# Finer-grained load and split of the first weight quarter at start-up, and a shorter last normalisation step

A Trainium2 kernel in raw Bass, reviewed for correctness before it was run.

## The reference

~~~python
import jax, jax.numpy as jnp
from jax import lax
import numpy as np
D_MODEL = 1024
BATCH = 1
SEQ = 512
DEPTH = 2
N_HEADS = 16
N_KV_HEADS = 2
HEAD_DIM = 64
GROUP = N_HEADS // N_KV_HEADS
ROT_DIM = HEAD_DIM // 4
ROPE_THETA = 500000.0
WINDOW = 128
BLOCK = 128
CONV_CH = D_MODEL // 2
CONV_WIDTH = 31
D_FF = -(-(8 * D_MODEL) // (3 * 256)) * 256
EPS = 1e-6
Q_W = N_HEADS * HEAD_DIM
KV_W = N_KV_HEADS * HEAD_DIM
IN_W = Q_W + 2 * KV_W + 2 * CONV_CH + 2 * D_MODEL
SPLITS = tuple(int(s) for s in np.cumsum([Q_W, KV_W, KV_W, CONV_CH, CONV_CH, D_MODEL])[:])
def rmsnorm(x, g):
    xf = x.astype(jnp.float32)
    y = xf * lax.rsqrt(jnp.mean(xf * xf, axis=-1, keepdims=True) + EPS)
    return (y * g.astype(jnp.float32)).astype(x.dtype)
def layernorm(x, g, b):
    xf = x.astype(jnp.float32)
    mu = jnp.mean(xf, axis=-1, keepdims=True)
    var = jnp.mean(jnp.square(xf - mu), axis=-1, keepdims=True)
    y = (xf - mu) * lax.rsqrt(var + EPS)
    return (y * g.astype(jnp.float32) + b.astype(jnp.float32)).astype(x.dtype)
def rope_tables(seq):
    inv_freq = ROPE_THETA ** (-jnp.arange(0, ROT_DIM, 2, dtype=jnp.float32) / ROT_DIM)
    ang = jnp.arange(seq, dtype=jnp.float32)[:, None] * inv_freq[None, :]
    return jnp.cos(ang), jnp.sin(ang)
def partial_rope(x, cos, sin):
    half = ROT_DIM // 2
    c = cos[None, :, None, :].astype(x.dtype)
    s = sin[None, :, None, :].astype(x.dtype)
    x1, x2, xp = x[..., :half], x[..., half:ROT_DIM], x[..., ROT_DIM:]
    return jnp.concatenate([x1 * c - x2 * s, x2 * c + x1 * s, xp], axis=-1)
def sliding_window_attention(q, k, v, sinks):
    B, T = q.shape[0], q.shape[1]
    nb = T // BLOCK
    qb = q.reshape(B, nb, BLOCK, N_KV_HEADS, GROUP, HEAD_DIM)
    def band(t):
        tp = jnp.pad(t, ((0, 0), (BLOCK, 0), (0, 0), (0, 0)))
        tp = tp.reshape(B, nb + 1, BLOCK, N_KV_HEADS, HEAD_DIM)
        return jnp.concatenate([tp[:, :-1], tp[:, 1:]], axis=2)
    kb, vb = band(k), band(v)
    scale = HEAD_DIM ** -0.5
    s = jnp.einsum('bnqkgd,bnskd->bnkgqs', qb, kb,
                   preferred_element_type=jnp.float32) * scale
    qi = jnp.arange(BLOCK)[:, None]
    sj = jnp.arange(2 * BLOCK)[None, :]
    rel = qi + BLOCK - sj
    kpos = jnp.arange(nb)[:, None, None] * BLOCK - BLOCK + sj
    mask = (rel >= 0) & (rel < WINDOW) & (kpos >= 0)
    s = jnp.where(mask[None, :, None, None], s, -jnp.inf)
    sink = sinks.astype(jnp.float32).reshape(N_KV_HEADS, GROUP)[None, None, :, :, None, None]
    m = jnp.maximum(jnp.max(s, axis=-1, keepdims=True), sink)
    p = jnp.exp(s - m)
    p = p / (jnp.sum(p, axis=-1, keepdims=True) + jnp.exp(sink - m))
    o = jnp.einsum('bnkgqs,bnskd->bnqkgd', p.astype(v.dtype), vb)
    return o.reshape(B, T, N_HEADS * HEAD_DIM)
def conformer_conv(u, ug, w_dw, b_dw, ln_g, ln_b, w_pw):
    a = u * jax.nn.sigmoid(ug)
    y = lax.conv_general_dilated(
        a, w_dw[:, None, :].astype(a.dtype), window_strides=(1,),
        padding=[(CONV_WIDTH - 1, 0)],
        dimension_numbers=('NWC', 'WIO', 'NWC'),
        feature_group_count=CONV_CH) + b_dw.astype(a.dtype)
    y = layernorm(y, ln_g, ln_b)
    y = jax.nn.silu(y)
    return jnp.einsum('btc,cd->btd', y, w_pw)
def first_inputs(seed: int = 0) -> dict:
    key = jax.random.key(seed)
    ks = jax.random.split(key, 16)
    f32 = jnp.float32
    def nrm(k, shape, scale):
        return jax.random.normal(k, shape, f32) * scale
    return {
        "x": nrm(ks[0], (BATCH, SEQ, D_MODEL), 1.0),
        "norm_mix": 1.0 + nrm(ks[1], (DEPTH, D_MODEL), 0.02),
        "w_in": nrm(ks[2], (DEPTH, D_MODEL, IN_W), D_MODEL ** -0.5),
        "q_norm": 1.0 + nrm(ks[3], (DEPTH, HEAD_DIM), 0.02),
        "k_norm": 1.0 + nrm(ks[4], (DEPTH, HEAD_DIM), 0.02),
        "sinks": nrm(ks[5], (DEPTH, N_HEADS), 0.5),
        "conv_w": nrm(ks[6], (DEPTH, CONV_WIDTH, CONV_CH), CONV_WIDTH ** -0.5),
        "conv_b": nrm(ks[7], (DEPTH, CONV_CH), 0.02),
        "conv_ln_g": 1.0 + nrm(ks[8], (DEPTH, CONV_CH), 0.02),
        "conv_ln_b": nrm(ks[9], (DEPTH, CONV_CH), 0.02),
        "w_conv_out": nrm(ks[10], (DEPTH, CONV_CH, D_MODEL), CONV_CH ** -0.5),
        "w_out": nrm(ks[11], (DEPTH, D_MODEL, D_MODEL), D_MODEL ** -0.5),
        "norm_ffn": 1.0 + nrm(ks[12], (DEPTH, D_MODEL), 0.02),
        "w_gate_up": nrm(ks[13], (DEPTH, D_MODEL, 2 * D_FF), D_MODEL ** -0.5),
        "w_down": nrm(ks[14], (DEPTH, D_FF, D_MODEL), D_FF ** -0.5),
    }
def first_block(x, norm_mix, w_in, q_norm, k_norm, sinks, conv_w, conv_b, conv_ln_g,
              conv_ln_b, w_conv_out, w_out, norm_ffn, w_gate_up, w_down):
    B, T = x.shape[0], x.shape[1]
    cos, sin = rope_tables(T)
    for l in range(DEPTH):
        h = rmsnorm(x, norm_mix[l])
        proj = jnp.einsum('btd,de->bte', h, w_in[l])
        q, k, v, u, ug, ga, gb = jnp.split(proj, SPLITS, axis=-1)
        q = q.reshape(B, T, N_HEADS, HEAD_DIM)
        k = k.reshape(B, T, N_KV_HEADS, HEAD_DIM)
        v = v.reshape(B, T, N_KV_HEADS, HEAD_DIM)
        q = partial_rope(rmsnorm(q, q_norm[l]), cos, sin)
        k = partial_rope(rmsnorm(k, k_norm[l]), cos, sin)
        a_out = sliding_window_attention(q, k, v, sinks[l])
        c_out = conformer_conv(u, ug, conv_w[l], conv_b[l], conv_ln_g[l],
                               conv_ln_b[l], w_conv_out[l])
        merged = jax.nn.sigmoid(ga) * a_out + jax.nn.sigmoid(gb) * c_out
        x = x + jnp.einsum('btd,de->bte', merged, w_out[l])
        h2 = rmsnorm(x, norm_ffn[l])
        gu = jnp.einsum('btd,df->btf', h2, w_gate_up[l])
        g, up = jnp.split(gu, 2, axis=-1)
        x = x + jnp.einsum('btf,fd->btd', jax.nn.silu(g) * up, w_down[l])
    return x
DEPTH_2 = 1
CHUNK = 128
RET_HEADS = 4
RET_DK = 128
RET_DV = 256
RET_QK_W = RET_HEADS * RET_DK
RET_V_W = RET_HEADS * RET_DV
SGU_GROUPS = 4
SGU_W = 1024
SGU_GW = SGU_W // SGU_GROUPS
D_FF_2 = 2816
CONV_W = 3
ROPE_BASE = 10000.0
IN_SPLITS = (RET_QK_W, RET_QK_W, RET_V_W, RET_V_W, SGU_W, SGU_W, D_MODEL, D_MODEL)
IN_W_2 = sum(IN_SPLITS)
def _rmsnorm(x, g):
    xf = x.astype(jnp.float32)
    y = xf * lax.rsqrt(jnp.mean(xf * xf, axis=-1, keepdims=True) + EPS)
    return (y * g.astype(jnp.float32)).astype(x.dtype)
def _layernorm(x, g=None, b=None):
    xf = x.astype(jnp.float32)
    mu = jnp.mean(xf, axis=-1, keepdims=True)
    var = jnp.mean(jnp.square(xf - mu), axis=-1, keepdims=True)
    y = (xf - mu) * lax.rsqrt(var + EPS)
    if g is not None:
        y = y * g.astype(jnp.float32) + b.astype(jnp.float32)
    return y.astype(x.dtype)
def _rotary(t):
    S, d = t.shape[1], t.shape[-1]
    half = d // 2
    inv_freq = 1.0 / (ROPE_BASE ** (jnp.arange(half, dtype=jnp.float32) / half))
    ang = jnp.arange(S, dtype=jnp.float32)[:, None] * inv_freq[None, :]
    cos = jnp.cos(ang)[None, :, None, :].astype(t.dtype)
    sin = jnp.sin(ang)[None, :, None, :].astype(t.dtype)
    t1, t2 = t[..., :half], t[..., half:]
    return jnp.concatenate([t1 * cos - t2 * sin, t1 * sin + t2 * cos], axis=-1)
def _to_chunks(t):
    B, S, H, d = t.shape
    return t.reshape(B, S // CHUNK, CHUNK, H, d).transpose(0, 3, 1, 2, 4)
def _from_chunks(t):
    B, H, N, C, d = t.shape
    return t.transpose(0, 2, 3, 1, 4).reshape(B, N * C, H, d)
def _retention_one_direction(q, k, v, log_gamma, strict):
    dt = q.dtype
    idx = jnp.arange(CHUNK, dtype=jnp.float32)
    diff = idx[:, None] - idx[None, :]
    mask = (diff > 0) if strict else (diff >= 0)
    lg = log_gamma[:, None, None]
    dmat = jnp.where(mask[None], jnp.exp(jnp.where(mask, diff, 0.0)[None] * lg), 0.0)
    s = jnp.einsum('bhncd,bhnmd->bhncm', q, k) * dmat[None, :, None].astype(dt)
    intra = jnp.einsum('bhncm,bhnme->bhnce', s, v)
    zeta = jnp.exp((CHUNK - 1.0 - idx)[None, :] * log_gamma[:, None]).astype(dt)
    xi = jnp.exp((idx + 1.0)[None, :] * log_gamma[:, None]).astype(dt)
    decay_c = jnp.exp(CHUNK * log_gamma).astype(dt)[None, :, None, None]
    kv = jnp.einsum('bhnmd,bhnme->nbhde', k, v * zeta[None, :, None, :, None])
    def step(state, kv_n):
        return decay_c * state + kv_n, state
    _, r_prev = lax.scan(step, jnp.zeros_like(kv[0]), kv)
    cross = jnp.einsum('bhncd,nbhde->bhnce', q * xi[None, :, None, :, None], r_prev)
    return intra + cross
def _retention_branch(q, k, v, g, ret_decay_logit, w_ret_o):
    B, S, _ = q.shape
    q = _rotary(q.reshape(B, S, RET_HEADS, RET_DK))
    k = _rotary(k.reshape(B, S, RET_HEADS, RET_DK)) * (RET_DK ** -0.5)
    v = v.reshape(B, S, RET_HEADS, RET_DV)
    log_gamma = jax.nn.log_sigmoid(ret_decay_logit.astype(jnp.float32))
    fwd = _retention_one_direction(_to_chunks(q), _to_chunks(k), _to_chunks(v), log_gamma[0], False)
    qb, kb, vb = (jnp.flip(t, axis=1) for t in (q, k, v))
    bwd = _retention_one_direction(_to_chunks(qb), _to_chunks(kb), _to_chunks(vb), log_gamma[1], True)
    o = _from_chunks(fwd) + jnp.flip(_from_chunks(bwd), axis=1)
    o = _layernorm(o).reshape(B, S, RET_V_W)
    return (o * jax.nn.silu(g)) @ w_ret_o
def _sgu_branch(u, sv, sgu_ln_g, sgu_ln_b, w_spatial, b_spatial, w_sgu_o):
    B, S, _ = u.shape
    u = jax.nn.gelu(u)
    sv = _layernorm(jax.nn.gelu(sv), sgu_ln_g, sgu_ln_b)
    svc = sv.reshape(B, S // CHUNK, CHUNK, SGU_GROUPS, SGU_GW)
    mixed = jnp.einsum('gpq,bnqgc->bnpgc', w_spatial, svc) + b_spatial.T[None, None, :, :, None]
    y = u * mixed.reshape(B, S, SGU_W)
    return y @ w_sgu_o
def _conv_gated_mlp(h, w_up, conv_w, conv_b, w_down):
    hid = h @ w_up
    c = hid.shape[-1]
    hid = lax.conv_general_dilated(
        hid, conv_w.reshape(CONV_W, 1, c), window_strides=(1,),
        padding=((CONV_W // 2, CONV_W // 2),),
        dimension_numbers=('NWC', 'WIO', 'NWC'), feature_group_count=c) + conv_b
    a, b = jnp.split(hid, 2, axis=-1)
    return (jax.nn.gelu(a) * b) @ w_down
def second_inputs(seed: int = 0) -> dict:
    key = jax.random.key(seed)
    ks = jax.random.split(key, 20)
    f32 = jnp.float32
    nrm = lambda k, shape, s: jax.random.normal(k, shape, f32) * s
    gamma0 = 1.0 - 2.0 ** (-5.0 - np.arange(RET_HEADS, dtype=np.float32))
    logit0 = jnp.asarray(np.log(gamma0) - np.log1p(-gamma0), f32)
    return {
        "x": nrm(ks[0], (BATCH, SEQ, D_MODEL), 1.0),
        "g_pre_mix": 1.0 + nrm(ks[1], (D_MODEL,), 0.05),
        "w_in": nrm(ks[2], (D_MODEL, IN_W_2), D_MODEL ** -0.5),
        "ret_decay_logit": logit0[None, :] + nrm(ks[3], (2, RET_HEADS), 0.1),
        "sgu_ln_g": 1.0 + nrm(ks[4], (SGU_W,), 0.05),
        "sgu_ln_b": nrm(ks[5], (SGU_W,), 0.02),
        "w_spatial": nrm(ks[6], (SGU_GROUPS, CHUNK, CHUNK), CHUNK ** -0.5),
        "b_spatial": nrm(ks[7], (SGU_GROUPS, CHUNK), 0.02),
        "w_ret_o": nrm(ks[8], (RET_V_W, D_MODEL), RET_V_W ** -0.5),
        "w_sgu_o": nrm(ks[9], (SGU_W, D_MODEL), SGU_W ** -0.5),
        "w_out": nrm(ks[10], (D_MODEL, D_MODEL), D_MODEL ** -0.5),
        "g_post_mix": 1.0 + nrm(ks[11], (D_MODEL,), 0.05),
        "g_pre_ffn": 1.0 + nrm(ks[12], (D_MODEL,), 0.05),
        "w_up": nrm(ks[13], (D_MODEL, 2 * D_FF_2), D_MODEL ** -0.5),
        "conv_w": nrm(ks[14], (CONV_W, 2 * D_FF_2), CONV_W ** -0.5),
        "conv_b": nrm(ks[15], (2 * D_FF_2,), 0.02),
        "w_down": nrm(ks[16], (D_FF_2, D_MODEL), D_FF_2 ** -0.5),
        "g_post_ffn": 1.0 + nrm(ks[17], (D_MODEL,), 0.05),
    }
def second_block(x, g_pre_mix, w_in, ret_decay_logit, sgu_ln_g, sgu_ln_b, w_spatial, b_spatial,
              w_ret_o, w_sgu_o, w_out, g_post_mix, g_pre_ffn, w_up, conv_w, conv_b, w_down,
              g_post_ffn):
    for _ in range(DEPTH_2):
        h = _rmsnorm(x, g_pre_mix)
        proj = h @ w_in
        q, k, v, g, u, sv, a_ret, a_sgu = jnp.split(proj, list(np.cumsum(IN_SPLITS)[:-1]), axis=-1)
        y_ret = _retention_branch(q, k, v, g, ret_decay_logit, w_ret_o)
        y_sgu = _sgu_branch(u, sv, sgu_ln_g, sgu_ln_b, w_spatial, b_spatial, w_sgu_o)
        merged = jax.nn.sigmoid(a_ret) * y_ret + jax.nn.sigmoid(a_sgu) * y_sgu
        x = x + _rmsnorm(merged @ w_out, g_post_mix)
        h2 = _rmsnorm(x, g_pre_ffn)
        x = x + _rmsnorm(_conv_gated_mlp(h2, w_up, conv_w, conv_b, w_down), g_post_ffn)
    return x
def setup_inputs(seed=0):
    out = dict(first_inputs(seed))
    for name, value in second_inputs(seed + 1).items():
        if name != "x":
            out[name + "_2"] = value
    return out
def reference(
    x, norm_mix, w_in, q_norm, k_norm, sinks, conv_w, conv_b, conv_ln_g, conv_ln_b, w_conv_out,
    w_out, norm_ffn, w_gate_up, w_down, g_pre_mix_2, w_in_2, ret_decay_logit_2, sgu_ln_g_2,
    sgu_ln_b_2, w_spatial_2, b_spatial_2, w_ret_o_2, w_sgu_o_2, w_out_2, g_post_mix_2,
    g_pre_ffn_2, w_up_2, conv_w_2, conv_b_2, w_down_2, g_post_ffn_2,
):
    x = first_block(
        x, norm_mix, w_in, q_norm, k_norm, sinks, conv_w, conv_b, conv_ln_g, conv_ln_b,
        w_conv_out, w_out, norm_ffn, w_gate_up, w_down,
    )
    return second_block(
        x, g_pre_mix_2, w_in_2, ret_decay_logit_2, sgu_ln_g_2, sgu_ln_b_2, w_spatial_2,
        b_spatial_2, w_ret_o_2, w_sgu_o_2, w_out_2, g_post_mix_2, g_pre_ffn_2, w_up_2, conv_w_2,
        conv_b_2, w_down_2, g_post_ffn_2,
    )
_drawn_inputs = setup_inputs
def setup_inputs(seed=0):
    import zlib
    import numpy as np
    out = dict(_drawn_inputs(seed))
    spreads = {}
    factors = {'norm_mix': 3.009,
     'q_norm': 8.0,
     'k_norm': 8.0,
     'sinks': 18.089,
     'conv_ln_g': 3.41,
     'conv_ln_b': 3.681,
     'sgu_ln_b_2': 20.338,
     'b_spatial_2': 19.359,
     'conv_b_2': 4.06,
     'sgu_ln_g_2': 5.611,
     'g_post_mix_2': 3.79,
     'g_pre_ffn_2': 3.029,
     'g_post_ffn_2': 4.334}
    for name, (base, spread) in spreads.items():
        noise = np.random.default_rng([zlib.crc32(name.encode()), seed]).standard_normal(out[name].shape)
        drawn = base * np.exp(spread * noise) if base else spread * noise
        out[name] = __import__('jax').numpy.asarray(drawn.astype(out[name].dtype))
    for name, factor in factors.items():
        out[name] = (out[name] * factor).astype(out[name].dtype)
    return out
~~~

## The kernel before

This version passed the check below.

Parts that the change does not touch are left out, as marked.

~~~python
from contextlib import ExitStack, contextmanager
import concourse.bass as bass
from concourse import mybir
import numpy as np
ALU = mybir.AluOpType
ACT = mybir.ActivationFunctionType
F32 = mybir.dt.float32
F32R = mybir.dt.float32r
P = 128
D = 1024
T = 512
KT = D // P
TB = T // P
DEPTH = 2
HEADS, KV_HEADS, HD = 16, 2, 64
QT = HEADS * HD // P
CONV_CH, TAPS = 512, 31
CT = CONV_CH // P
PADW = T + 32
FF = 2816
FT = FF // P
EPS = 1e-6
ROT = HD // 4
RH, DK, DV = 4, 128, 256
SGU_G = 4
DWIN = T + (TB - 1) * P
CH = 2048
PAIR = HD // (ROT // 2)
HALF = FT // 2 * P
TAPS_U, TAPS_KV = ((2, 3), (3, 3, 1), (3, 2, 3)), (1, 1, 1)
TAPS_Q = ((2, 0, 4, 2),) + (QT - 1) * ((2, 2, 3, 3),)
TAPS_B = (2, 1, 7, 5, 6, 2)
assert sum(map(sum, TAPS_U)) + sum(TAPS_KV) + sum(map(sum, TAPS_Q)) + sum(TAPS_B) == CT * TAPS
WARM = 6
TABLES_DURING = {0: (1, 2), 1: (3,)}
LN_EXP = "natural_log_exp_and_others"
SIGMOID = "sigmoid_and_others"
SILU = "silu_and_others"
L_UG, L_KV, L_QG, L_GB, L_CO, L_OUT, L_GU, L_DOWN = 4, 2, 8, 4, 2, 4, 22, 16
L_CHUNKS = L_UG + L_KV + L_QG + L_GB + L_CO + L_OUT + L_GU + L_DOWN
S_SV, S_U, S_SGU, S_RET, S_AR, S_RO, S_OUT, S_UP, S_DOWN = 4, 4, 8, 12, 4, 4, 4, 22, 11
L_MM = 58
KEPT = 12
OUT_ORDER = (0, 4, 1, 5, 2, 6, 3, 7)
GATE_UP = L_UG + L_KV + L_QG + L_GB + L_CO + L_OUT
DOWN_ORDER = tuple(range(KEPT, FT)) + tuple(range(KEPT))
S_CHUNKS = S_SV + S_U + S_SGU + S_RET + S_AR + S_RO + S_OUT + S_UP + S_DOWN
N_CHUNKS = DEPTH * L_CHUNKS + S_CHUNKS
C_ID, C_MASK = 0, 128
C_N = 384
A_QN, A_KN, A_SINK, A_CW, A_CB, A_LG, A_LB, A_GF, A_GN = 0, 1, 2, 18, 142, 146, 150, 154, 162
A_N = 170
B_G0, B_GP, B_GF, B_GO, B_DL, B_CV = 0, 8, 16, 24, 32, 40
B_N = B_CV + 8 * FT
# ... lines 55 to 93 left out
def program(nc, W, X, CONST, PARL, PARS, ROPE1, ROPE2, SGT, DIST, GOUT, OUT, strides):
    with ExitStack() as ctx:
        def sb(name, shape, dt=F32):
            return ctx.enter_context(nc.sbuf_tensor(name, shape, dt))
        def phase(*tensors):
            made = []
            with ExitStack() as inner:
                for name, shape, dt in tensors:
                    made.append(inner.enter_context(nc.sbuf_tensor(name, shape, dt)))
# ... lines 103 to 167 left out
            ("q_turned", [P, T], F32), ("k_turned", [P, T], F32), ("q_swapped", [P, T], F32))
        _, _, dist = phase(("msgu_d", [P, KT, T], F32), ("og_d", [P, KT // 2, T], F32), ("dist", [P, 2, DWIN], F32))
        _, _, ogh, ogl, ar = phase(
            ("msgu_", [P, KT, T], F32), ("og_", [P, KT, T], F32), ("og_hi", [P, KT, T], F32R),
            ("og_lo", [P, KT, T], F32R), ("sig_ar", [P, KT, T], F32))
        z, wo = phase(("z", [P, KT, T], F32), ("w_out", [P, S_OUT, 2, CH], F32R))
        def psum(name, shape):
            return ctx.enter_context(nc.psum_tensor(name, shape, F32))
        mm = [psum("mm0", [P, T]), psum("mm1", [P, T])]
        sp = [psum("sp0", [P, 4, 256]), psum("sp1", [P, 4, 256])]
        spf = [t[:, :, :].rearrange("p a b -> p (a b)") for t in sp]
        ob = psum("ob", [P, T])
        mi = psum("misc", [P, T])
        def sem(name):
            return ctx.enter_context(nc.semaphore(name))
        s_x0 = sem("first_tile_loaded")
        s_xk = [sem("second_tile_loaded"), sem("third_tile_loaded"), sem("fourth_tile_loaded"),
                sem("fifth_tile_loaded"), sem("sixth_tile_loaded"), sem("seventh_tile_loaded"), sem("x_loaded")]
        s_w0 = [sem("first_quarter1_loaded"), sem("first_quarter2_loaded"), sem("first_quarter3_loaded")]
        s_w1 = [sem("second_quarter0_loaded"), sem("second_quarter1_loaded")]
        s_cst = sem("constants_loaded")
        s_par = sem("params_loaded")
        s_tab = sem("sgu_tables_loaded")
        s_tab2 = sem("ret_tables_loaded")
        s_raw = [sem("raw_loaded0"), sem("raw_loaded1")]
        s_front = [sem("front_half_loaded0"), sem("front_half_loaded1")]
        s_whi = sem("w_hi_ready")
        s_w = sem("w_ready")
        s_mm = sem("tile_ready")
        s_half = sem("half_done")
        s_mmf = sem("tile_taken")
        s_ms = sem("misc_ready")
        s_msf = sem("misc_taken")
        s_fn = sem("scalar_value")
        s_val = sem("vector_value")
        s_in = sem("in_ready")
        s_sub = sem("operand_ready")
# ... lines 205 to 267 left out
        TH = T // 2
# ... lines 269 to 272 left out
        rows = [(spf[1][:, 0:T], spf[1][:, T:2 * T]), (ob[:], mi[:]), *up_banks]
        halves = (slice(0, TH), slice(TH, T))
        ident = cst[:, C_ID:C_ID + P]
        ones = onr[:, 0, :].bitcast(F32)
        two = onr[:, 1, 0:P:HD].bitcast(F32)
        ems, kt, kr, ks = (ga[:, k, :] for k in range(4, KT))
        LEAD = TAPS - 1
        def tile(t, m, lo=0, hi=T):
            if isinstance(m, int):
                return t[:, m, lo:hi]
            return t[:, bass.ds(m, 1), lo:hi].rearrange("p a t -> p (a t)")
        def col(t, c):
            return t[:, c:c + 1] if isinstance(c, int) else t[:, bass.ds(c, 1)]
        def r32(ap):
            return ap.bitcast(F32)
        HK = KT // 2
        OP = CH // 4
        quarters = tuple(slice(i * OP, (i + 1) * OP) for i in range(4))
        A12, A22, A21, A11 = (slice(i * OP, (i + 1) * OP) for i in range(4))
        T1, T2, B21, B11, T3, T4, B22 = range(7)
        first_half, second_half = slice(0, TH), slice(TH, T)
        HIGH, LOW, SUM = range(3)
        def token_operand(part, o, k):
            if o < 3:
                return (erh, erl, erf)[part][:, o, k, :]
            t, o = (xh, xl, xf)[part], o - 3
            return t[:, 2 * o + k // 2, k % 2 * TH:k % 2 * TH + TH]
        def spot(t, n):
            return t[:, n // 4, n % 4 * OP:n % 4 * OP + OP]
        def flat(t):
            return t[:, :, :].rearrange("p a c -> p (a c)")
        def first_and_second_sum(t):
            return flat(t)[:, OP:3 * OP]
        def twelve_and_twenty_two(t, p):
            return t[:, :, :].rearrange("p a (b c) -> p (a b) c", b=4)[:, 3:8:3 + p % 2, :]
        bank_x = [four[0][:, 0:TH], four[1][:, 0:TH]]
        bank_y = [spf[a][:, 0:TH] for a in range(2)]
# ... lines 310 to 317 left out
        def _(e):
            L = Loops(e, "sp", strides)
            w_free, raw_q, k_in, k_turned = (L.count(s) for s in (s_w, s_qr, s_kr, s_kt))
            operands = L.count(s_so)
            def load_free(n, slot, read, cols=CH):
                e.wait_ge(s_so, read)
                e.dma_start(raw[:, slot, 0:cols],
                            W[bass.ds(n, 1), :, 0:cols].rearrange("a p c -> (a p) c")).then_inc(s_raw[slot], 16)
            def swap_pairs(dst, src):
                for to, at in ((0, 1), (1, 0)):
                    e.dma_start(dst[to:P:PAIR, :], src[at:P:PAIR, :]).then_inc(s_sw, 16)
            def swap_halves(dst, src, told):
                for to, at in ((slice(0, DK // 2), slice(DK // 2, DK)), (slice(DK // 2, DK), slice(0, DK // 2))):
                    e.dma_start(dst[to, :], src[at, :]).then_inc(told, 16)
            def load(n, slot, cols=CH):
                e.wait_ge(s_w, w_free.next())
                e.dma_start(raw[:, slot, 0:cols],
                            W[bass.ds(n, 1), :, 0:cols].rearrange("a p c -> (a p) c")).then_inc(s_raw[slot], 16)
            def stage(n0, pairs, cols=(CH, CH)):
                with L.loop(0, pairs) as i:
                    for c in range(2):
                        load(n0 + i * 2 + c, c, cols[c])
            def first_weights(n, cs, landed):
                e.dma_start(raw[:, n, cs], W[n:n + 1, :, cs].rearrange("a p c -> (a p) c")).then_inc(landed, 16)
            def x_tiles(a, b, landed):
                e.dma_start(x[:, a:b, :], X[a:b].rearrange("k p t -> p k t")).then_inc(landed, 16)
            w_free.skip(1)
            x_tiles(0, 1, s_x0)
            x_tiles(1, 2, s_xk[0])
            first_weights(0, quarters[1], s_w0[0])
            x_tiles(2, 3, s_xk[1])
            x_tiles(3, 4, s_xk[2])
            first_weights(0, quarters[2], s_w0[1])
            x_tiles(4, 5, s_xk[3])
            x_tiles(5, 6, s_xk[4])
            first_weights(0, quarters[3], s_w0[2])
            x_tiles(6, 7, s_xk[5])
            x_tiles(7, KT, s_xk[6])
            first_weights(1, quarters[0], s_w1[0])
            first_weights(1, quarters[1], s_w1[1])
            first_weights(1, slice(CH // 2, CH), s_raw[1])
            w_free.skip(1)
            e.dma_start(pars[:, KT:], PARS[:, KT:]).then_inc(s_cst, 16)
            e.dma_start(cst[:], CONST[:]).then_inc(s_cst, 16)
            with L.loop(0, DEPTH) as l:
                n = e.snap(l * L_CHUNKS)
                w_free.skip(1)
# ... lines 365 to 453 left out
        def _(e):
            L = Loops(e, "pool", strides)
# ... lines 456 to 463 left out
            def sums_by_dma(l, p):
                a, n = p % 2, l * L_CHUNKS + GATE_UP + p
                raws[a].skip(16)
                if p < 2:
                    e.wait_ge(s_raw[a], raws[a].now())
                else:
                    e.wait_ge(s_front[a], fronts[a].next(16))
# ... lines 471 to 484 left out
            def q_scale():
# ... lines 486 to 493 left out
                e.wait_ge(s_po, own.now())
                e.tensor_tensor(r, r, t, ALU.mult).then_inc(s_qn, scale.up())
            e.memset(tD[:], 0.0).then_inc(s_po, own.up())
            e.memset(tC[:, 0:P], 1.0).then_inc(s_po, own.up())
# ... lines 498 to 520 left out
        def _(e):
            L = Loops(e, "act", strides)
# ... lines 523 to 539 left out
            def prep(slot, cols=CH, after_half=False):
                e.wait_ge(s_raw[slot], raws[slot].next(16))
                if after_half:
                    e.wait_ge(s_half, half.next())
# ... lines 544 to 546 left out
            def prep_out(c):
                e.wait_ge(s_raw[c % 2], raws[c % 2].next(16))
                e.wait_ge(s_mm, tiles.now())
                e.activation(wo[:, c, 0, :], raw[:, c % 2, :], ACT.Copy).then_inc(s_whi, whi_out.up())
            def prep_part(slot, cs):
                e.activation(whi[:, slot, cs], raw[:, slot, cs], ACT.Copy).then_inc(s_whi, whi_out.up())
            def inverse_root(src, dst, signal=None):
                e.activation(src, src, ACT.Ln).then_inc(s_ao, own.up())
                e.wait_ge(s_ao, own.now())
                told = signal or fn
                e.activation(dst, src, ACT.Exp, scale=-0.5).then_inc(told.sem, told.up())
            def hi(dst, src, scale=1.0):
                e.activation(dst, src, ACT.Copy, scale=scale).then_inc(s_fn, fn.up())
            def square(src, k):
                e.activation(tile(sq, k), src, ACT.Square).then_inc(s_sq, sq_out.up())
# ... lines 562 to 564 left out
            def head_root():
                e.wait_ge(s_msf, misc_taken.next())
                e.activation(ks, kt, ACT.Ln).then_inc(s_ao, own.up())
                e.wait_ge(s_ao, own.now())
                e.activation(kr, ks, ACT.Exp, scale=-0.5).then_inc(s_ao, own.up())
                e.wait_ge(s_ao, own.now())
                e.activation(ks, kr, ACT.Square).then_inc(s_r2, r2.up())
            def up_gate(slot, cols=CH):
# ... lines 573 to 587 left out
            def normalise(h):
                e.wait_ge(s_rl, dens.next())
                for n in range(TB):
                    p = pr[:, h, n, (P if n == 0 else 0):256]
                    last = e.activation(p, p, ACT.Copy, scale=rl[:, 4 * h + n:4 * h + n + 1])
                last.then_inc(s_p, probs.up())
            def copy_turned(h):
                e.wait_ge(s_pt, turned.next())
                e.activation(pt[:, h, :], spf[h][:, 0:896], ACT.Copy).then_inc(s_pc, copied.up())
            def raw_query():
                e.wait_ge(s_mm, tiles.next())
                e.activation(sq[:, 0, :], mm[0][:], ACT.Square).then_inc(s_sqq, sqq.up())
                e.activation(ssum[:], mm[0][:], ACT.Copy, scale=parl[:, A_QN:A_QN + 1]).then_inc(s_qr, raw_q.up())
            def scale_guess():
                e.wait_ge(s_hm, means.next())
                e.activation(qs[:, 1, :], qs[:, 0, :], ACT.Ln).then_inc(s_ao, own.up())
                e.wait_ge(s_ao, own.now())
                e.activation(qs[:, 1, :], qs[:, 1, :], ACT.Exp, scale=-0.5).then_inc(s_qx, guess.up())
            def first_hi(ks):
                for k in ks:
                    hi(xh[:, k, :], x[:, k, :], pars[:, B_G0 + k:B_G0 + k + 1])
            def first_square(ks):
                for k in ks:
                    e.activation(ga[:, k, :], x[:, k, :], ACT.Square).then_inc(s_sq, sq_out.up())
            e.dma_start(pars[:, 0:KT], PARS[:, 0:KT]).then_inc(s_x0, 16)
            e.dma_start(raw[:, 0, quarters[0]], W[0:1, :, quarters[0]].rearrange("a p c -> (a p) c")).then_inc(s_raw[0], 16)
            e.preload_act_table_set(LN_EXP)
            e.wait_ge(s_po, 5)
            e.activation(onr[:, :, :], tC[:, 0:2 * P].rearrange("p (a b) -> p a b", a=2), ACT.Copy).then_inc(s_one, 1)
            e.wait_ge(s_x0, 32)
            first_hi((0,))
            prep(0, CH // 4)
            e.wait_ge(s_xk[0], 16)
            first_hi((1,))
            e.wait_ge(s_w0[0], 16)
            prep_part(0, quarters[1])
            e.wait_ge(s_xk[1], 16)
            first_hi((2,))
            e.wait_ge(s_xk[2], 16)
            first_hi((3,))
            first_square((0,))
            e.wait_ge(s_w0[1], 16)
            prep_part(0, quarters[2])
            e.wait_ge(s_xk[3], 16)
            first_hi((4,))
            first_square((1,))
            e.wait_ge(s_xk[4], 16)
            first_hi((5,))
            e.wait_ge(s_w0[2], 16)
            prep_part(0, quarters[3])
            first_square((2,))
            e.wait_ge(s_xk[5], 16)
# ... lines 640 to 647 left out
            added.skip(KT)
            e.wait_ge(s_raw[1], raws[1].next(16))
            prep_part(1, slice(CH // 2, CH))
            sum_hi()
            for l in range(0, DEPTH):
                e.preload_act_table_set(LN_EXP)
                e.wait_ge(s_msf, misc_taken.next())
                e.activation(rstd[:], ems, ACT.Ln).then_inc(s_ao, own.up())
                e.wait_ge(s_ao, own.now())
                e.activation(rstd[:], rstd[:], ACT.Exp, scale=-0.5).then_inc(s_fn, fn.up())
                up_gate(0, CH // 2)
                up_gate(1, CH // 2)
# ... lines 660 to 662 left out
                e.activation(sq[:, 1, :], pr[:, 0, 0:2, :].rearrange("p a b -> p (a b)"),
                             ACT.Square).then_inc(s_ao, own.up())
                e.wait_ge(s_ao, own.now())
                hi(sumh[:], sq[:, 1, :])
                e.preload_act_table_set(LN_EXP)
# ... lines 668 to 733 left out
                for t in range(CT):
# ... lines 735 to 739 left out
                    else:
                        silu.then_inc(s_ao, own.up())
                        e.wait_ge(s_ao, own.now())
                        hi(cvh[:, t, :], y[:, t, :])
                tiles.skip(2)
# ... lines 745 to 760 left out
                def landed(slot):
                    e.wait_ge(s_raw[slot], raws[slot].next(16))
                def front_landed(slot):
                    e.wait_ge(s_front[slot], fronts[slot].next(16))
                def token_high(o, k, src, scale=1.0):
                    hi(token_operand(HIGH, o, k), src, scale)
                def first_and_second_high(p):
                    e.wait_ge(s_ds, sums.next())
                    e.activation(first_and_second_sum(whi), raw[:, p % 2, 2 * OP:CH], ACT.Copy).then_inc(s_sh, high.up())
                def other_highs(p):
                    e.activation(twelve_and_twenty_two(whi, p),
# ... lines 772 to 852 left out
                e.wait_ge(s_msf, misc_taken.next())
                e.activation(tC[:], tC[:], ACT.Ln).then_inc(s_ao, own.up())
                copied_out(copy_2[1], bank_x[1], 3)
                e.wait_ge(s_ao, own.now())
                e.activation(rstd[:], tC[:], ACT.Exp, scale=-0.5).then_inc(s_fn, fn.up())
                e.preload_act_table_set(SILU)
                e.wait_ge(s_val, val.next())
# ... lines 860 to 967 left out
            e.wait_ge(s_val, val.next())
            e.activation(sm[:, 1, :], sm[:, 0, :], ACT.Exp, scale=-1.0).then_inc(s_fn, fn.up())
            for i in range(0, S_SGU // 4):
                for c in range(2):
# ... lines 972 to 974 left out
            def decay_table(hd):
                e.wait_ge(s_val, val.next())
                e.activation(dtab[:, hd, :], dtab[:, hd, :], ACT.Exp).then_inc(s_fn, fn.up())
            decay_table(0)
            v_out, centred = L.count(s_vt), L.count(s_vc)
# ... lines 980 to 1064 left out
            def square_half(src, m, hs):
                e.activation(sq[:, m % 2, hs], src[:, m, hs], ACT.Square).then_inc(s_sqv, sqv.up())
            def root_half(hs):
                e.wait_ge(s_msf, misc_taken.next())
                inverse_root(tD[:, hs], rstd[:, hs])
            def new_x(m, hs, dst):
                e.wait_ge(s_val, val.next())
                hi(xh[:, m, hs], x[:, m, hs], pars[:, B_GF + m:B_GF + m + 1])
                e.activation(dst, x[:, m, hs], ACT.Square).then_inc(s_sqv, sqv.up())
            first, second = halves
            for m in range(KT):
# ... lines 1076 to 1122 left out
                    gated_conv(i * 2 + c, 1 - c)
            gelu()
            x_rows(0)
            next_weights(1)
            act_high(FT - 2)
            for b in range(1, TB):
                x_rows(b)
            gelu()
            act_high(FT - 1)
            e.preload_act_table_set(LN_EXP)
            for c in range(2, S_DOWN):
                prep(c % 2, after_half=True)
            for b, pair in enumerate(rows):
                for d, bank in enumerate(pair):
                    e.wait_ge(s_mm, tiles.next())
                    e.activation((tC, tD)[d][:], bank, ACT.Square, scale=float(D) ** -0.5,
                                 accum_out=mx[:, 2 * b + d:2 * b + d + 1]).then_inc(s_sqv, sqv.up())
                e.wait_ge(s_val, val.next())
                inverse_root(rt[:, b:b + 1], rt[:, b:b + 1])
        @block.vector
        def _(e):
            L = Loops(e, "dve", strides)
            whi_in, w_out, tiles, taken = L.count(s_whi), L.count(s_w), L.count(s_mm), L.count(s_mmf)
            misc, misc_taken, fn, val = L.count(s_ms), L.count(s_msf), L.count(s_fn), L.count(s_val)
            in_out, sub, rot, own = L.count(s_in), L.count(s_sub), L.count(s_rot), L.count(s_do)
            zs, zero, qo, scores = (L.count(s) for s in (s_zs, s_zero, s_q, s_s))
            mxs, ex, probs = (L.count(s) for s in (s_m, s_e, s_p))
            r2, ogs, sqq = L.count(s_r2), L.count(s_og), L.count(s_sqq)
            raw_q, sums, means, scale, dens = (L.count(s) for s in (s_qr, s_hs, s_hm, s_qn, s_rl))
            o_in, o_taken, gate, gel, par = (L.count(s) for s in (s_o, s_of, s_ga, s_gel, s_par))
            fin, sqv, swaps, k_swaps, k_out = (L.count(s) for s in (s_fin, s_sqv, s_sw, s_sk, s_kr))
            k_turned, squares, added = L.count(s_kt), L.count(s_sq), L.count(s_sum)
            highs, operands, wsums = L.count(s_sh), L.count(s_so), L.count(s_ds)
            done, copies, products = L.count(s_sm), L.count(s_sc), L.count(s_sv)
            combos, kept = L.count(s_cmb), L.count(s_cv)
            firsts = [L.count(s_a1[0]), L.count(s_a1[1])]
            squares.skip(KT)
# ... lines 1160 to 1171 left out
            TT, TS, STT = e.tensor_tensor, e.tensor_scalar, e.scalar_tensor_tensor
# ... lines 1173 to 1175 left out
            def prep(slot, cols=CH, first=0):
                e.wait_ge(s_whi, whi_in.next())
                TT(wlo[:, slot, first:cols], raw[:, slot, first:cols], r32(whi[:, slot, first:cols]),
                   ALU.subtract).then_inc(s_w, w_out.up())
            def prep_out(c):
                e.wait_ge(s_whi, whi_in.next())
                TT(wo[:, c, 1, :], raw[:, c % 2, :], r32(wo[:, c, 0, :]), ALU.subtract).then_inc(s_w, w_out.up())
            def take(dst, bank, op_in=None):
                e.wait_ge(s_mm, tiles.next())
                TT(dst, four[bank], rstd[:] if op_in is None else op_in, ALU.mult).then_inc(s_mmf, taken.up())
            def mean_square(n, dst):
                e.wait_ge(s_ms, misc.next())
                TS(dst, mi[:], 1.0 / n, EPS, ALU.mult, ALU.add).then_inc(s_msf, misc_taken.up())
            def input_norm(dst, zero=True):
                mean_square(D, dst)
# ... lines 1191 to 1204 left out
            def prep_and_sum():
                e.wait_ge(s_whi, whi_in.next())
                for cs in (slice(0, CH // 2), slice(CH // 2, CH)):
                    TT(wlo[:, 1, cs], raw[:, 1, cs], r32(whi[:, 1, cs]), ALU.subtract).then_inc(s_w, w_out.up())
                    if cs.start == 0:
                        lo(ssr[:], ssum[:], sumh[:], rot)
            def first_lo(ks):
                for k in ks:
                    in_lo(k, pars[:, B_G0 + k:B_G0 + k + 1])
            def first_part(slot, cs):
                e.wait_ge(s_whi, whi_in.next())
                return TT(wlo[:, slot, cs], raw[:, slot, cs], r32(whi[:, slot, cs]), ALU.subtract)
            def add_first(k, dst=ga[:, 0, :]):
                e.wait_ge(s_sq, k + 1)
                if k > 1:
                    e.wait_ge(s_do, own.now())
                return TT(dst, ga[:, 0, :], ga[:, k, :], ALU.add)
            e.wait_ge(s_x0, 32)
            first_lo((0,))
            first_part(0, quarters[0]).then_inc(s_w, w_out.up())
            first_lo((1,))
            first_part(0, quarters[1]).then_inc(s_do, own.up())
            e.wait_ge(s_do, own.now())
            first_lo((2, 3))
            first_part(0, quarters[2]).then_inc(s_w, w_out.up())
            first_lo((4,))
            add_first(1).then_inc(s_do, own.up())
            first_lo((5,))
            first_part(0, quarters[3]).then_inc(s_do, own.up())
            add_first(2).then_inc(s_do, own.up())
            first_lo((6, 7))
            first_part(1, quarters[0]).then_inc(s_do, own.up())
            e.wait_ge(s_do, own.now())
            first_part(1, quarters[1]).then_inc(s_w, w_out.up())
            for k in range(3, KT - 1):
                add_first(k).then_inc(s_do, own.up())
            add_first(KT - 1, ssum[:]).then_inc(s_sum, 1)
            e.sem_inc(s_sum, KT - 1)
            first_part(1, quarters[2]).then_inc(s_do, own.up())
            lo(ssr[:], ssum[:], sumh[:], rot)
            e.wait_ge(s_do, own.now())
            TT(wlo[:, 1, quarters[3]], raw[:, 1, quarters[3]], r32(whi[:, 1, quarters[3]]),
               ALU.subtract).then_inc(s_w, w_out.up())
            first = sum(TAPS_U[0])
            taps = [(0, j) for j in range(first)]
# ... lines 1250 to 1255 left out
            def convolve(count):
                for t, j in taps[at[0]:at[0] + count]:
                    w = parl[:, A_CW + t * TAPS + j:A_CW + t * TAPS + j + 1]
                    a = apad[:, t, j:j + T]
                    if j == 0:
                        TS(y[:, t, :], a, w, parl[:, A_CB + t:A_CB + t + 1], ALU.mult, ALU.add).then_inc(s_do, own.up())
                    else:
                        e.wait_ge(s_do, own.now(own.n - tapped[t]))
# ... lines 1264 to 1266 left out
            for l in range(0, DEPTH):
# ... lines 1268 to 1279 left out
                def softmax_max(s, h):
                    e.wait_ge(s_s, scores.next())
                    if h == 0:
                        e.wait_ge(s_qn, scale.next())
                    hs = slice(4 * h, 4 * h + 4)
                    sink = parl[:, A_SINK + 2 * s + h:A_SINK + 2 * s + h + 1]
                    L.park(s_idle)
                    for n in range(TB):
                        w0 = P if n == 0 else 0
                        j = 4 * h + n
                        e.tensor_tensor_reduce(pr[:, h, n, w0:256], sp[h][:, n, w0:256], cst[:, C_MASK + w0:C_MASK + 256],
                                               qs[:, 1, j:j + 1], sink, ALU.add, ALU.max,
                                               mx[:, j:j + 1]).then_inc(s_do, own.up())
                    e.wait_ge(s_do, own.now())
                    TS(ng[:, hs], mx[:, hs], -1.0, None, ALU.mult).then_inc(s_m, mxs.up())
                def denominator(h):
                    e.wait_ge(s_e, ex.next())
# ... lines 1297 to 1318 left out
                e.wait_ge(s_o, o_in.next())
                TS(rt[:], ob[:, 0:T:P], HD * EPS, None, ALU.mult).then_inc(s_of, o_taken.up())
                up_gate(1)
                convolve(TAPS_U[0][1])
# ... lines 1323 to 1331 left out
                step(STT(kt, ems, HD * EPS, mi[:], ALU.mult, ALU.add))
                TS(kt, kt, 1.0 / HD, None, ALU.mult).then_inc(s_msf, misc_taken.up())
                e.memset(swapped1, 0.0).then_inc(s_do, own.up())
                prep(1)
# ... lines 1336 to 1418 left out
                e.wait_ge(s_do, own.now())
                TT(wlo[:, 1, back], raw[:, 1, back], r32(whi[:, 1, back]), ALU.subtract).then_inc(s_w, w_out.up())
                take(gb[4], 0)
                e.wait_ge(s_ms, misc.next())
                TS(tB[:, 0:T], mi[:], 1.0 / CONV_CH, None, ALU.mult).then_inc(s_msf, misc_taken.up())
                e.wait_ge(s_msf, misc_taken.now())
                for t in range(CT):
# ... lines 1426 to 1435 left out
                e.wait_ge(s_whi, whi_in.next())
                TT(wlo[:, 0, front], raw[:, 0, front], r32(whi[:, 0, front]), ALU.subtract).then_inc(s_w, w_out.up())
                e.wait_ge(s_fn, fn.next())
                for t in range(CT):
# ... lines 1440 to 1448 left out
                take(gb[7], 1)
                TT(wlo[:, 0, back], raw[:, 0, back], r32(whi[:, 0, back]), ALU.subtract).then_inc(s_w, w_out.up())
                merged = (tD, tB)
                for m in range(KT + 1):
# ... lines 1453 to 1543 left out
                def up_takes(p, product, copy):
                    e.wait_ge(s_sm, done.now(-product))
                    e.wait_ge(s_sc, copies.now(-copy))
                    TT(tB[:, 0:TH], bank_x[p % 2], copy_5[p % 2], ALU.add).then_inc(s_sv, products.up())
                TS(minus_g, parl[:, A_GF:A_GF + KT], -1.0, None, ALU.mult).then_inc(s_val, val.up())
                e.wait_ge(s_val, val.now())
                for k in range(HK - 1):
# ... lines 1551 to 1686 left out
            for i in range(2):
                prep(0)
                if i == 0:
                    e.wait_ge(s_o, o_in.next())
                    TS(rt[:], ob[:, 0:T:P], 1.0, None, ALU.mult).then_inc(s_of, o_taken.up())
                    e.wait_ge(s_of, o_taken.now())
                for b in range(TB):
                    e.wait_ge(s_mm, tiles.next())
                    TS(sv[:, b, i * T:i * T + T], four[wide_banks[b]], rt[:, b:b + 1], None, ALU.mult).then_inc(s_mmf, taken.up())
                    if b:
                        piece(b - 1, i)
# ... lines 1698 to 1702 left out
            e.wait_ge(s_do, own.now())
            TS(mv[:, :, 1:2], mv[:, :, 1:2], EPS, None, ALU.add).then_inc(s_val, val.up())
            e.wait_ge(s_tab, 64)
            e.wait_ge(s_fn, fn.next())
# ... lines 1707 to 1773 left out
            def v_lo(hd, b):
                lo(rvl[:, b, :], values(hd, b), rvh[:, b, :])
            def turn_a(dst, src, scale):
                e.wait_ge(s_mmf, taken.now())
                STT(dst[:], src[:, 0:T], scale, rope2[:, 0, :], ALU.mult, ALU.mult).then_inc(s_do, own.up())
            def turn_b(dst, src, swap, landed, scale, dst_hi, dst_lo):
                e.wait_ge(landed.sem, landed.next(32))
                STT(src[:, 0:T], swap[:], scale, rope2[:, 1, :], ALU.mult, ALU.mult).then_inc(s_do, own.up())
                e.wait_ge(s_do, own.now())
                TT(dst[:], dst[:], src[:, 0:T], ALU.add).then_inc(s_val, val.up())
                lo(dst_lo[:], dst[:], dst_hi[:], qo)
            def output_variance():
                e.wait_ge(s_ms, misc.next())
                TS(sq[:, 0, :], mi[:], 1.0 / DV, EPS * DV * DV, ALU.mult, ALU.add).then_inc(s_msf, misc_taken.up())
            def gate_output(hd):
                e.wait_ge(s_fn, fn.next())
# ... lines 1790 to 1879 left out
            def add_square(m, hs):
                e.wait_ge(s_sqv, sqv.next())
                e.wait_ge(s_do, own.now())
                return TT(ssum[:, hs], ssum[:, hs], sq[:, m % 2, hs], ALU.add)
            def add_one(m, hs):
                add_square(m, hs).then_inc(s_do, own.up())
            def half_norm(hs):
                e.wait_ge(s_ms, misc.next())
                TS(tD[:, hs], mi[:, hs], 1.0 / D, EPS, ALU.mult, ALU.add).then_inc(s_msf, misc_taken.up())
                e.memset(ssum[:, hs], 0.0).then_inc(s_do, own.up())
                e.wait_ge(s_fn, fn.next())
# ... lines 1891 to 1929 left out
            new_lo(KT - 1, second)
            e.wait_ge(s_sqv, sqv.next(KT))
            for n in (KT // 2, KT // 4):
                step(TT(z[:, 0:n, second], z[:, 0:n, second], z[:, n:2 * n, second], ALU.add))
# ... lines 1934 to 1963 left out
            for i in range(0, S_UP // 2 - 1):
                b0 = e.snap(i * 16)
                for c in range(2):
                    gated_conv(i * 2 + c, b0 + (B_CV + 8 * c), c)
            gated_conv(FT - 2, B_CV + 8 * (FT - 2), 0)
            take_up(tA, up_banks[1][0])
            take_up(tB, up_banks[1][1])
            three_taps(B_CV + 8 * (FT - 1), tA, tC).then_inc(s_val, val.up())
            three_taps(B_CV + 8 * (FT - 1) + 4, tB, tD).then_inc(s_do, own.up())
            gated_product()
            lo(tile(actl, FT - 1), tD[:], tile(acth, FT - 1))
            for c in range(2, S_DOWN):
                prep(c % 2)
            e.wait_ge(s_gout, 16)
            for b, pair in enumerate(rows):
                for d, bank in enumerate(pair):
                    cs = slice(d * T, d * T + T)
                    e.wait_ge(s_sqv, sqv.next())
                    if d:
                        TS(rt[:, b:b + 1], mx[:, 2 * b:2 * b + 1], mx[:, 2 * b + 1:2 * b + 2], EPS,
                           ALU.add, ALU.add).then_inc(s_val, val.up())
                    TT(zr[:, b, cs], bank, gout[:, cs], ALU.mult).then_inc(s_do, own.up())
                e.wait_ge(s_fn, fn.next())
                e.wait_ge(s_do, own.now())
                for d in range(2):
                    cs = slice(d * T, d * T + T)
                    STT(zr[:, b, cs], zr[:, b, cs], rt[:, b:b + 1], xr[:, b, cs],
                        ALU.mult, ALU.add).then_inc(s_fin, fin.up())
        @block.tensor
        def _(e):
            L = Loops(e, "pe", strides)
            w_in, tiles, half, taken = L.count(s_w), L.count(s_mm), L.count(s_half), L.count(s_mmf)
            misc, misc_taken, inp, sub, rot = (L.count(s) for s in (s_ms, s_msf, s_in, s_sub, s_rot))
            sqq, q_in, kv_in, scores = (L.count(s) for s in (s_sqq, s_q, s_kv, s_s))
            probs, turned, copied, o_out = (L.count(s) for s in (s_p, s_pt, s_pc, s_o))
            means = L.count(s_hm)
            sums, k_turned, k_doubled = (L.count(s) for s in (s_hs, s_kt, s_kd))
            combos, operands, done = L.count(s_cmb), L.count(s_so), L.count(s_sm)
            copies, products, kept = L.count(s_sc), L.count(s_sv), L.count(s_cv)
# ... lines 2003 to 2006 left out
            MM = e.matmul
# ... lines 2008 to 2286 left out
            def token_major(slot, bank, b, ready=None, free=taken):
# ... lines 2288 to 2295 left out
                ins.then_inc(s_mm, tiles.up())
            def wide(slot, b, ready=None, parts=False):
                ts = slice(b * P, (b + 1) * P)
                for j in range(KT // 2):
# ... lines 2300 to 2542 left out
def kernel(**inputs):
# ... lines 2544 to 2546 left out
    W = np.zeros((N_CHUNKS, P, CH), np.float32)
# ... lines 2548 to 2562 left out
    def all_tiles(m, order=range(KT)):
        for c in range(0, KT, 2):
            tiles_chunk((m, order[c] * P), (m, order[c + 1] * P))
    def up_chunks(m, parts=(0, 1, 2, 3)):
        for t in range(FT):
            tiles_chunk((m, t * P), (m, FF + t * P))
# ... lines 2569 to 2580 left out
    for l in range(DEPTH):
# ... lines 2582 to 2600 left out
        p[:, A_QN] = np.tile(a["q_norm"][l][head_order()], 2)
        p[:, A_KN] = np.tile(a["k_norm"][l][head_order()], 2)
# ... lines 2603 to 2648 left out
    for _ in range(2):
        nc = bacc.Bacc("TRN2", target_bir_lowering=False, num_devices=1)
        args = [nc.dram_tensor(f"in_{n}_dram", v.shape, F32, kind="ExternalInput").ap() for n, v in arrays.items()]
        args.append(nc.dram_tensor("out_0_dram", (P, TB, D), F32, kind="ExternalOutput").ap())
# ... lines 2653 to 2657 left out
~~~

## The change

The change trims latency at both ends of the kernel. At the start, the first quarter of weight chunk 0 is loaded and split into high and low parts in two 256-column pieces, one issued from the ACT queue and one from the SP queue, so that the first matmuls can begin after half as much data. At the end, VectorE adds EPS to the first half's mean square as soon as that half is ready. ScalarE then adds the second half in its `Ln`, whose bias operand holds the first half and EPS; this takes one VectorE step off the path to the inverse root.

~~~diff
--- before.py
+++ after.py
@@ -182,8 +182,9 @@
             return ctx.enter_context(nc.semaphore(name))
         s_x0 = sem("first_tile_loaded")
         s_xk = [sem("second_tile_loaded"), sem("third_tile_loaded"), sem("fourth_tile_loaded"),
                 sem("fifth_tile_loaded"), sem("sixth_tile_loaded"), sem("seventh_tile_loaded"), sem("x_loaded")]
+        s_wk = sem("first_quarter_second_part_loaded")
         s_w0 = [sem("first_quarter1_loaded"), sem("first_quarter2_loaded"), sem("first_quarter3_loaded")]
         s_w1 = [sem("second_quarter0_loaded"), sem("second_quarter1_loaded")]
         s_cst = sem("constants_loaded")
         s_par = sem("params_loaded")
@@ -287,8 +288,9 @@
             return ap.bitcast(F32)
         HK = KT // 2
         OP = CH // 4
         quarters = tuple(slice(i * OP, (i + 1) * OP) for i in range(4))
+        parts = tuple(slice(i * OP // 2, (i + 1) * OP // 2) for i in range(2))
         A12, A22, A21, A11 = (slice(i * OP, (i + 1) * OP) for i in range(4))
         T1, T2, B21, B11, T3, T4, B22 = range(7)
         first_half, second_half = slice(0, TH), slice(TH, T)
         HIGH, LOW, SUM = range(3)
@@ -342,8 +344,9 @@
             def x_tiles(a, b, landed):
                 e.dma_start(x[:, a:b, :], X[a:b].rearrange("k p t -> p k t")).then_inc(landed, 16)
             w_free.skip(1)
             x_tiles(0, 1, s_x0)
+            first_weights(0, parts[1], s_wk)
             x_tiles(1, 2, s_xk[0])
             first_weights(0, quarters[1], s_w0[0])
             x_tiles(2, 3, s_xk[1])
             x_tiles(3, 4, s_xk[2])
@@ -609,15 +612,17 @@
             def first_square(ks):
                 for k in ks:
                     e.activation(ga[:, k, :], x[:, k, :], ACT.Square).then_inc(s_sq, sq_out.up())
             e.dma_start(pars[:, 0:KT], PARS[:, 0:KT]).then_inc(s_x0, 16)
-            e.dma_start(raw[:, 0, quarters[0]], W[0:1, :, quarters[0]].rearrange("a p c -> (a p) c")).then_inc(s_raw[0], 16)
+            e.dma_start(raw[:, 0, parts[0]], W[0:1, :, parts[0]].rearrange("a p c -> (a p) c")).then_inc(s_raw[0], 16)
             e.preload_act_table_set(LN_EXP)
             e.wait_ge(s_po, 5)
             e.activation(onr[:, :, :], tC[:, 0:2 * P].rearrange("p (a b) -> p a b", a=2), ACT.Copy).then_inc(s_one, 1)
             e.wait_ge(s_x0, 32)
             first_hi((0,))
-            prep(0, CH // 4)
+            prep(0, CH // 8)
+            e.wait_ge(s_wk, 16)
+            prep_part(0, parts[1])
             e.wait_ge(s_xk[0], 16)
             first_hi((1,))
             e.wait_ge(s_w0[0], 16)
             prep_part(0, quarters[1])
@@ -1137,9 +1142,13 @@
                     e.wait_ge(s_mm, tiles.next())
                     e.activation((tC, tD)[d][:], bank, ACT.Square, scale=float(D) ** -0.5,
                                  accum_out=mx[:, 2 * b + d:2 * b + d + 1]).then_inc(s_sqv, sqv.up())
                 e.wait_ge(s_val, val.next())
-                inverse_root(rt[:, b:b + 1], rt[:, b:b + 1])
+                e.wait_ge(s_sqv, sqv.now())
+                e.activation(sm[:, b, 0:1], mx[:, 2 * b + 1:2 * b + 2], ACT.Ln,
+                             bias=rt[:, b:b + 1]).then_inc(s_ao, own.up())
+                e.wait_ge(s_ao, own.now())
+                e.activation(rt[:, b:b + 1], sm[:, b, 0:1], ACT.Exp, scale=-0.5).then_inc(s_fn, fn.up())
         @block.vector
         def _(e):
             L = Loops(e, "dve", strides)
             whi_in, w_out, tiles, taken = L.count(s_whi), L.count(s_w), L.count(s_mm), L.count(s_mmf)
@@ -1220,9 +1229,11 @@
                     e.wait_ge(s_do, own.now())
                 return TT(dst, ga[:, 0, :], ga[:, k, :], ALU.add)
             e.wait_ge(s_x0, 32)
             first_lo((0,))
-            first_part(0, quarters[0]).then_inc(s_w, w_out.up())
+            first_part(0, parts[0]).then_inc(s_w, w_out.up())
+            first_part(0, parts[1]).then_inc(s_do, own.up())
+            e.wait_ge(s_do, own.now())
             first_lo((1,))
             first_part(0, quarters[1]).then_inc(s_do, own.up())
             e.wait_ge(s_do, own.now())
             first_lo((2, 3))
@@ -1978,11 +1989,10 @@
             for b, pair in enumerate(rows):
                 for d, bank in enumerate(pair):
                     cs = slice(d * T, d * T + T)
                     e.wait_ge(s_sqv, sqv.next())
-                    if d:
-                        TS(rt[:, b:b + 1], mx[:, 2 * b:2 * b + 1], mx[:, 2 * b + 1:2 * b + 2], EPS,
-                           ALU.add, ALU.add).then_inc(s_val, val.up())
+                    if d == 0:
+                        TS(rt[:, b:b + 1], mx[:, 2 * b:2 * b + 1], EPS, None, ALU.add).then_inc(s_val, val.up())
                     TT(zr[:, b, cs], bank, gout[:, cs], ALU.mult).then_inc(s_do, own.up())
                 e.wait_ge(s_fn, fn.next())
                 e.wait_ge(s_do, own.now())
                 for d in range(2):
~~~

## The check

The check is the build for the chip, then a run in the instruction-level simulator with its race detector on. The run must end, and the outputs must be finite and agree with the reference within bounds. The ways it can end:

A. it passes
B. a data race: two accesses to the same memory (SBUF, PSUM or DRAM) that nothing orders, a PSUM bank conflict among them
C. a semaphore race: a wait that different increments can meet, or an increment or clear that is not ordered with a wait and can change what the wait sees
D. deadlock or hang: instructions wait on each other for ever, whether the build finds the cycle, the simulator stops, or the run times out
E. NaN or inf turns up in an output or on the way
F. wrong values: finite, but they differ from the reference by more than the check allows
G. a read of memory that was never written or still holds another tile's data, or an access out of bounds
H. the build refuses the kernel: no space, an operand or instruction that the hardware rules do not allow, or a check of the builder such as low-precision accumulation
I. the chip stops the program with an error

## The review, before the run

**Slices.** `OP` is 512, so `parts` is 0:256 and 256:512, exactly the old `quarters[0]`. `prep(0, CH // 8)` covers 0:256 and `prep_part(0, parts[1])` the rest. No column is skipped or written twice.

**Load semaphores.** `s_raw[0]` still gets 16 from the ACT-issued DMA, and `prep` still waits for 16. `s_wk` is new, gets one increment of 16 from `first_weights(0, parts[1], s_wk)`, and has one wait at 16. No other increment can meet that wait.

**`s_whi` counts.** ScalarE now raises it for part 0, part 1, quarter 1 and onward. VectorE takes `whi_in.next()` in the same order: `parts[0]`, `parts[1]`, `quarters[1]`. Both sides grew by one. VectorE's read of `raw` part 1 follows the DMA through ScalarE's wait on `s_wk`.

**`s_w` counts.** Chunk 0 still raises `s_w` twice, now for `parts[0]` and `quarters[2]`. TensorE's waits and SP's `w_free` skips therefore stay valid. SP cannot reuse slot 0 early on account of part 1, because VectorE waits for that subtract before any later `s_w` increment.

**TensorE and part 1 (main suspicion in the first half).** The first `s_w` increment for chunk 0 now covers only columns 0:256. Part 1 raises `s_do`, VectorE waits on it, and only then does `first_lo((1,))` run and signal x tile 1. The old code published `quarters[1]` in the same way, before `first_lo((2, 3))`.
- The load order pairs two x tiles with each quarter, which points to a k-major chunk. Part 1 is then k=1, which TensorE cannot multiply before x tile 1's low half is signalled.
- If the chunk were tile-major, part 1 would be k=2 and 3, which are gated later still.
- ScalarE's write of `whi` part 1 is covered by the same chain.

**Deadlock at the start.** VectorE now holds tile 1 until part 1 lands. ScalarE's start-up steps up to `prep_part(0, parts[1])` have no wait on VectorE, so there is no cycle. The extra `s_do` increment is harmless to `convolve`, whose waits are relative to `own.n`.

**Last norm, counts.** Per row block there is one `s_val` increment (moved to `d == 0`), one ScalarE `val.next()`, two `s_sqv`, one `s_ao` and one `s_fn`, as before. VectorE passes `d == 0` after the first square alone, so ScalarE's wait on `s_val` can be met.

**Last norm, data.**
- `mx[:, 2b]` is read by VectorE after its `sqv.next()`.
- `mx[:, 2b+1]` is ScalarE's own accumulator output. The Trainium skill's VectorE page records a ScalarE accumulator output read stale when used as the next op's `scale` with no semaphore. Here `e.wait_ge(s_sqv, sqv.now())` closes that.
- `rt[:, b]` goes from VectorE's write through `s_val` to the `Ln` bias read, through `s_ao` to the `Exp` overwrite, and through `s_fn` to VectorE's read.
- VectorE writes column b+1 only after its `s_fn` wait for b, and the column differs anyway.

**Numerics.** By the skill's ScalarE activation page, ACTIVATE computes func(scale·in + bias), so this is ln(mx1 + mx0 + EPS). The old sum differs only in rounding. `LN_EXP` is already loaded.

**PSUM.** The bank reads keep their old order: VectorE reads a bank only after ScalarE's square of it.

**Least trusted place.** The scratch `sm[:, b, 0:1]` for b up to 3. The declaration of `sm` is not shown. Visible uses touch rows 0 and 1, so a shape with fewer than four rows would be out of bounds, and a phase-shared address could overlap live data such as `xr` or `zr`. Indexing the middle axis by b suggests at least four rows, and the tensor looks like a small one for the decay constants, last needed in retention. Each element is written by `Ln` before `Exp` reads it. A smaller risk is a hidden redefinition of `parts` or `s_wk`; the visible `parts` in `wide` is only a parameter.

Chances: A 84%, B 5%, C 2%, D 2%, E 1%, F 2%, G 2%, H 2%, I 0%.

Forecast: A

## The result

The version passed the check. It also gave the right result on a Trainium2 chip.

## Which parts matter

Each of these was run through the same check:

- the change without its part at lines 346 to 613 (from `x_tiles(1, 2, s_xk[0])`) of the kernel before: deadlocked ("DeadlockException: Deadlock detected! / simulate(): machine quiescent with 32 timeline(s) still parked — deadlock: /   core 0 I-1110: parked on SemWait { wait: SyncWait { sync_type: semaphore, id: 108, ant_name: Some("first_quarter_second_part_loaded"), wait_mode: sem_ge_imm, wait_value: Some(16), wait_reg: None }, receive_overhead_ns: 8 }")
- the change without its part at lines 1141 to 1141 (from `inverse_root(rt[:, b:b + 1], rt[:, b:b + 1])`) of the kernel before: gave wrong values ("output 0 (1, 512, 1024): relative error 2.684e-01 (under 2e-2 is asked for); farthest at (0, 413, 615): 28.304916381835938 for 19.667543411254883")
- the change without its part at lines 1224 to 1984 (from `first_part(0, quarters[0]).then_inc(s_w, w_out.up())`) of the kernel before: failed with a data race ("RaceCondition: Single-core race (core 0) / READ(w_raw) without proper synchronization with prior op WRITE(w_raw) that updates first_quarter_second_part_loaded to 16, but this READ only waited on first_quarter_second_part_loaded >= 0. The prior op is SDMA packets on HWDGE queue of SP (qSPDynamicHW) engines 0,1,2,3,4,5,6,7,8,9,10,11,12,13,14,15 (#1 on engine 0). / Prior Instruction I-53 :  SP DMACopy out=[dt.float32@w_raw_set+256:[[4096, 128], [1, 256]]] in=[dt.float32@in_w_dram_set+256:[[2048, 128], [1, 256]]] queue=qSPDynamicHW mode=Copy oob_is_err=True ")

## Why

Three runs each leave out one part of the change. All three fail, and each failure shows something that the part left out supplies.

**The second load and its wait.** SP issues `first_weights(0, parts[1], s_wk)` right after `x_tiles(0, 1, s_x0)`. ScalarE runs `prep(0, CH // 8)`, then `e.wait_ge(s_wk, 16)`, then `prep_part(0, parts[1])`. That SP DMA is the only visible increment of `s_wk`, worth 16, and ScalarE's line is the only visible wait. With the DMA part put back to its old form, ScalarE's wait stayed but nothing raised the semaphore. The run ended with an instruction parked on `first_quarter_second_part_loaded` at 16. The tool counts 32 parked timelines; how the others depend on this one is not printed.

**VectorE's read of columns 256:512.** ScalarE raises `s_whi` once per part. VectorE takes `whi_in.next()` once in each `first_part`, in the order `parts[0]`, `parts[1]`, `quarters[1]`. The second take therefore lies behind ScalarE's wait on `s_wk`, and this orders the DMA before the read of `raw`.

With the VectorE part put back, `first_part(0, quarters[0])` reads all 512 columns after one take, which covers only 0:256. The detector reported a READ of `w_raw` against the SP DMA that writes 256 columns from offset 256, with the reader having waited only for `>= 0`. The printed text does not name the reader. It fits VectorE, because ScalarE reads those columns only after its own wait. The printed text shows nothing of the later one-off in the `s_whi` counts.

**TensorE's read of part 1.** `s_w` still rises twice for chunk 0, for `parts[0]` and for `quarters[2]`, so the old counts stand. Part 1 raises `s_do`, VectorE waits for it, and only then runs `first_lo((1,))`. TensorE's lines are left out; if it reads these columns only after a wait on the signal of x tile 1's low half or of a later one, that chain orders them. The pass with the race detector on agrees. Dropping this one wait was not run.

**The sum of the two halves.** VectorE now writes only `mx[:, 2b] + EPS` into `rt[:, b]`. ScalarE computes `Ln` of `mx[:, 2b+1]` with that value as `bias`, so both halves and EPS enter the root. With ScalarE's part put back, `inverse_root` saw the first half and EPS without the second half. The relative error was 2.684e-01 against a bound of 2e-2. An argument about half its size gives an inverse root about 1.4 times too large, which fits the direction of the printed values.

**Ordering at the end.** `s_val` orders VectorE's `rt` before the `Ln`. `e.wait_ge(s_sqv, sqv.now())` orders ScalarE's own `accum_out` before it. `s_ao` orders `Ln` before `Exp`, and `s_fn` orders `Exp` before VectorE's read. Each row block still has one `s_val`, two `s_sqv`, one `s_ao` and one `s_fn`. The wait can end because VectorE's `d == 0` step needs only the first square.

**What the evidence leaves open.** No run removes the `s_sqv` wait alone, so its necessity rests on reading. The shape of `sm` lies in lines left out. The pass shows only that using `sm[:, b, 0:1]` here was neither refused nor harmful. No run shown measures whether the change saves time.

## On a chip

The version also gave the right result on a Trainium2 chip. The Trainium skill's page "VectorE: DVE Perf Modes" reports that on trn2 a ScalarE accumulator output used as the next op's `scale` is read stale without a semaphore, so the `s_sqv` wait in the code is a line to keep. Nothing shown tells whether a chip run without that wait would fail here.

## The review in hindsight

The review forecast A and was right. The deciding step at the start was the `s_whi` count: "Both sides grew by one", together with tying VectorE's read of part 1 to ScalarE's wait on `s_wk`. The race in the run without the VectorE part shows that this link carries the ordering.

At the end, the deciding steps were writing out the new argument as "ln(mx1 + mx0 + EPS)" and noticing that `mx[:, 2b+1]` is ScalarE's own accumulator output, guarded by `s_sqv`. The run that kept the old `inverse_root` confirms that the new `Ln` must bring in the second half as its input, now that `rt`, its bias, holds only the first half and EPS.

The doubt about `sm` was reasonable, since its declaration lies in lines left out, and it was rightly kept as a small chance.

## What to carry to other kernels

When one load is split in two, follow the second piece through every engine: its DMA increment, the wait, the forwarded increment and each reader's count. Here a missing DMA gave a deadlock, and a reader left at the old granularity gave a data race. When a sum is divided between two engines, write out the full expression after the change, because here a half moved on one side alone gave wrong values. If an engine then reads its own accumulator output, look for a wait between the two instructions on a semaphore that the first one raises, at a count that includes its increment.
